# A change to a kernel

A Trainium2 kernel in raw Bass. Each change is traced through the code before it is run; then its result is given, and at the end why.

## The inputs

From the reference program:

~~~python
D_MODEL = 1024
BATCH = 1
SEQ = 1024
DEPTH = 1
DEC_BATCH = 8
DEC_SEQ = 1
PAST_LEN = 512
PAGE_SIZE = 128
N_META = 16
N_HEADS = 16
N_KV_HEADS = 4
HEAD_DIM = 64
ATTN_WIDTH = N_HEADS * HEAD_DIM
IDX_HEADS = 4
IDX_DIM = 64
TOP_K_MAX = 256
Q_BLOCK = 128
D_INNER = 2 * D_MODEL
SSD_HEAD_DIM = 64
SSD_HEADS = D_INNER // SSD_HEAD_DIM
SSD_GROUPS = 4
HEADS_PER_GROUP = SSD_HEADS // SSD_GROUPS
D_STATE = 128
CONV_W = 4
CONV_DIM = D_INNER + 2 * SSD_GROUPS * D_STATE
CHUNK = 128
D_FF = ((8 * D_MODEL // 3 + 127) // 128) * 128
EPS = 1e-6
IN_SPLITS = (ATTN_WIDTH, N_KV_HEADS * HEAD_DIM, N_KV_HEADS * HEAD_DIM, IDX_HEADS * IDX_DIM, IDX_DIM, IDX_HEADS,
             D_INNER, CONV_DIM, SSD_HEADS, D_MODEL, D_MODEL)
IN_COLS = sum(IN_SPLITS)
kernel_name = "hybrid_dsa_ssd_macaron_step"
~~~

The reference program's inputs, by name, type and shape:

~~~text
x_prompt: float32 [1, 1024, 1024]
x_sample: float32 [8, 1, 1024]
cache_k: float32 [1, 40, 128, 4, 64]
cache_v: float32 [1, 40, 128, 4, 64]
cache_kidx: float32 [1, 40, 128, 64]
state_ssm: float32 [1, 8, 32, 64, 128]
state_conv: float32 [1, 8, 3, 3072]
page_table: int32 [8, 4]
meta_tokens: float32 [16, 1024]
g_ffn1: float32 [1, 1024]
w_ffn1_gate: float32 [1, 1024, 2816]
w_ffn1_up: float32 [1, 1024, 2816]
w_ffn1_down: float32 [1, 2816, 1024]
g_mix: float32 [1, 1024]
w_in: float32 [1, 1024, 9060]
g_q: float32 [1, 64]
g_k: float32 [1, 64]
conv_w: float32 [1, 4, 3072]
conv_b: float32 [1, 3072]
dt_bias: float32 [1, 32]
a_log: float32 [1, 32]
d_skip: float32 [1, 32]
g_ssd_norm: float32 [1, 2048]
w_attn_out: float32 [1, 1024, 1024]
w_ssd_out: float32 [1, 2048, 1024]
w_o: float32 [1, 1024, 1024]
g_ffn2: float32 [1, 1024]
w_ffn2_gate: float32 [1, 1024, 2816]
w_ffn2_up: float32 [1, 1024, 2816]
w_ffn2_down: float32 [1, 2816, 1024]
~~~

## The kernel

This version passes the check below. Parts that the changes do not touch are left out, as marked.

~~~python
import functools
from contextlib import ExitStack
import concourse.bass as bass
from concourse import mybir
ALU = mybir.AluOpType
ACT = mybir.ActivationFunctionType
F32 = mybir.dt.float32
F32R = mybir.dt.float32r
BF16 = mybir.dt.bfloat16
I32 = mybir.dt.int32
U32 = mybir.dt.uint32
AX_X = mybir.AxisListType.X
P = 128
D = 1024
KD = D // P
META, SEQ, NS = 16, 1024, 8
# ... lines 17 to 21 left out
HD, NH, NKV = 64, 16, 4
# ... lines 23 to 26 left out
DI, DSTATE, SH, SG = 2048, 128, 32, 4
CONVD = DI + 2 * SG * DSTATE
# ... lines 29 to 50 left out
        self.eng, self.sem, self.n = eng, sem, 0
# ... lines 52 to 60 left out
def build(nc, A, O):
    ctx = ExitStack()
    with ctx:
        ctx.enter_context(nc.allow_non_contiguous_dma(reason="small parameter vectors"))
        def sem(name):
            return ctx.enter_context(nc.semaphore(name))
        BASE = 16512
# ... lines 68 to 187 left out
        NB = CONVD // P
        NXB = DI // P
# ... lines 190 to 193 left out
        rss = a.take("rss", [P, SG, NS])
# ... lines 195 to 230 left out
        NCH = 1 + SEQ // P
        ttok = at("ttok", [P, NCH, TF], F32, ki2_off)
# ... lines 233 to 241 left out
        bcD = nc.dram_tensor("bcD", (NS, 2 * SG * DSTATE), F32).ap()
        vnD = O["v_sample"]
        setA = ctx.enter_context(nc.psum_tensor("setA", [P, 3, 512], F32))
        setB = ctx.enter_context(nc.psum_tensor("setB", [P, 3, 512], F32))
        bankC = ctx.enter_context(nc.psum_tensor("bankC", [P, 512], F32))
        bankD = ctx.enter_context(nc.psum_tensor("bankD", [P, 512], F32))
        SETS = [setA, setB]
        CD = [bankC, bankD]
# ... lines 250 to 280 left out
        def dst_cols(slot, tile=None):
            return (wraw if tile is None else tile)[:, slot, :].rearrange("p (k n) -> p k n", k=KD)
        def load_tile(sp, n, half, slot, src, first=False):
# ... lines 284 to 287 left out
        def split_tile(pool, n, half, slot, used=None, hi=None, lo=None):
# ... lines 289 to 292 left out
            pool.tensor_tensor(dst_cols(slot, hi), dst_cols(slot), ones[:, :].unsqueeze(1).to_broadcast([P, KD, P]),
# ... lines 294 to 301 left out
        def gemm_tile(pe, n, q, slot, ready=None, free=True, between=None):
            pe.wait_ge(w_split, n + 1)
            for c, (o, w) in enumerate(CH):
# ... lines 305 to 308 left out
                for k in range(KD):
                    mm = products(pe, SETS[slot][:, c, 0:w], whi[:, slot, bass.ts(k, P)],
# ... lines 311 to 315 left out
        def gemm_pair(pe, n, q, ready, between=None):
            pe.wait_ge(w_split, n + 1)
            for c, (o, w) in enumerate(CH):
                if ready is not None:
                    pe.wait_ge(ready[0], ready[1] + c + 1)
                for j in range(2):
# ... lines 322 to 325 left out
                    for k in range(KD):
                        mm = products(pe, SETS[j][:, c, 0:w], whi[:, j, bass.ts(k, P)], wlo[:, j, bass.ts(k, P)],
# ... lines 328 to 331 left out
        def pool_consts(pool, ch):
            for t, val in ((ident, 0.0), (ones, 1.0), (blk, 0.0), (tri, 1.0), (delta8, 0.0), (hm, 0.0), (rep, 1.0),
                           (eps, EPS)):
                ch.run(pool.memset(t[tuple(slice(None) for _ in t.shape)], val))
# ... lines 336 to 350 left out
        for h in range(2):
            hs = slice(h * HD, (h + 1) * HD)
            PARAMS.append((gq[hs, :], A["g_q"][0].rearrange("(p a) -> p a", a=1)))
            PARAMS.append((gk[hs, :], A["g_k"][0].rearrange("(p a) -> p a", a=1)))
# ... lines 355 to 365 left out
        def act_rows(act):
# ... lines 367 to 371 left out
            for i, (dst, _, r0, n) in enumerate(ROWS):
                act.activation(dst[:, :], setB[:, 0, r0:r0 + n], ACT.Identity).then_inc(g1_loaded if i == 0 else rows_evac, 1)
            for h in range(2):
                hs = slice(h * HD, (h + 1) * HD)
                act.activation(dsk[hs, :], skips[hs, :].rearrange("p (k h) -> p k h", h=2)[:, :, h], ACT.Identity)\
                    .then_inc(rows_evac, 1)
            act.activation(cw[:, :, :], setB[:, 1, 0:NTAPS].rearrange("p (j k) -> p k j", j=4), ACT.Identity)\
# ... lines 379 to 403 left out
        def act_round(act, r, c):
            o, w = CH[c]
            for half in range(2):
                ks = slice(4 * half, 4 * half + 4)
                act.wait_ge(hf_done, 6 * r + 2 * c + half + 1)
                act.activation(hhi[:, ks, o:o + w], hf[:, ks, o:o + w], ACT.Identity).then_inc(hr_done, 1)
# ... lines 410 to 435 left out
        def dve_low(v, r, c):
            o, w = CH[c]
            for half in range(2):
                ks = slice(4 * half, 4 * half + 4)
# ... lines 440 to 561 left out
        def dve_down(v, f, i):
            for m in range(KD):
                for c, (o, w) in enumerate(CH):
                    u = 3 * m + c
                    v.wait_ge(down_done, i * 24 + (f * 24 * NI + u + 1))
                    v.scalar_tensor_tensor(X[:, m, o:o + w], CD[u % 2][:, 0:w], 0.5, X[:, m, o:o + w],
                                           ALU.mult, ALU.add).then_inc(down_evac, 1)
        def dve_ffn(v, f, ch):
# ... lines 570 to 576 left out
            for c, (o, w) in enumerate(CH):
                for m in range(KD):
# ... lines 579 to 584 left out
                    v.scalar_tensor_tensor(X[:, m, o:o + w], CD[u % 2][:, 0:w], 0.5, X[:, m, o:o + w],
                                           ALU.mult, ALU.add).then_inc(down_evac, 1)
# ... lines 587 to 629 left out
        def act_dt_store(act):
# ... lines 631 to 636 left out
            act.dma_start(tokD[META:L, :].rearrange("(c p) f -> p c f", p=P), ttok[:, 1:NCH, :]).then_inc(acs_stored, 16)
        def pe_dt_tokens(pe):
            pe.wait_ge(acs_ready, 1)
            pe.wait_ge(tok_evac, NT + 1)
            for c in range(NCH):
# ... lines 642 to 645 left out
                if c in (4, NCH - 1):
                    mm.then_inc(tt_done, 1)
        def dve_dt(v, ch):
            v.wait_ge(gemm_evac[1], 3 * ORD_IN + 3)
            v.tensor_scalar(dtT[:, :], dtT[:, :], dtb[:, 0:1], None, ALU.add).then_inc(dt_step, 1)
# ... lines 651 to 653 left out
            v.tensor_scalar(dl[:, :], dt_t[:, :], 1.0, None, ALU.add).then_inc(dt_step, 1)
            v.wait_ge(dt_step, 3)
            ch.run(v.tensor_scalar(de[:, :], dt_t[:, :], 1.0, -1.0, ALU.add, ALU.add))
            ch.run(v.tensor_scalar(dn[:, :], de[:, :], 0.0, None, ALU.is_equal))
            ch.run(v.tensor_tensor(de[:, :], de[:, :], dn[:, :], ALU.add))
            v.wait_ge(dt_exp, 3)
            ch.run(v.tensor_tensor(dl[:, :], dl[:, :], dn[:, :], ALU.add))
# ... lines 661 to 663 left out
            ch.run(v.scalar_tensor_tensor(dtT[:, :], dtT[:, :], 0.0, dl[:, :], ALU.max, ALU.add))
# ... lines 665 to 667 left out
            for c in range(NCH):
                o, w = tok0(c)
                ch.step(v.tensor_tensor_scan(acsT[:, o:o + w], de[:, o:o + w], dn[:, o:o + w], 0.0, ALU.mult, ALU.add))
            v.tensor_copy(acsT[:, L:T], dn[:, L:T]).then_inc(acs_ready, 1)
        def dve_dt_tokens(v):
            v.wait_ge(tt_done, 2)
            v.tensor_copy(ttok[:, 0:5, 0:2 * SH], bankC[:, 0:320].rearrange("p (c f) -> p c f", f=64)).then_inc(tt_evac, 1)
            v.tensor_copy(ttok[:, 5:NCH, 0:2 * SH], bankD[:, 0:(NCH - 5) * 64].rearrange("p (c f) -> p c f", f=64))\
# ... lines 676 to 721 left out
        def pe_in(pe):
# ... lines 723 to 740 left out
            def index_scores(slot):
                for u in range(*IDX_SLOT[slot]):
                    t, h, o = IDX_UNITS[u]
                    pe.wait_ge(*((idx_relu, u - 1) if u >= 2 else (nrt_done, NU - 1 + u)))
                    hs = slice((h % 2) * HD, (h % 2) * HD + HD)
                    qn, n = QROWS[t], min(512, WID[t] - o)
                    pe.matmul(CD[u % 2][0:qn, 0:n], qiT[hs, h // 2, t * P:t * P + qn], ki2[hs, o:o + n],
# ... lines 748 to 768 left out
        def act_in(act):
# ... lines 770 to 772 left out
            def head_square(u, j, c):
# ... lines 774 to 778 left out
                act.activation(nsq[:, u % 2, 0:w], SETS[j % 2][:, c, 0:w], ACT.Square).then_inc(nsq_done, 1)
# ... lines 780 to 798 left out
            for j, (dst, k) in enumerate(HEADS):
# ... lines 800 to 802 left out
                for c, (o, w) in enumerate(CH):
# ... lines 804 to 807 left out
                    act.activation(flat(dst, k)[0:rows, o:o + w], SETS[j % 2][0:rows, c, 0:w], ACT.Identity)\
# ... lines 809 to 826 left out
            for j in range(2):
                for c, (o, w) in enumerate(CH):
                    act.wait_ge(gemm_done[j], 3 * (ORD_IN + 8) + c + 1)
                    act.activation(spill2[:, j, o:o + w], SETS[j][:, c, 0:w], ACT.Silu).then_inc(gemm_evac[j], 1)
# ... lines 831 to 841 left out
            def raw(b):
# ... lines 843 to 846 left out
                for c, (o, w) in enumerate(CH):
                    act.wait_ge(gemm_done[j], 3 * (q + i) + c + 1)
                    if c == 2:
                        act.activation(rtail[:, b, :], SETS[j][:, c, w - 24:w], ACT.Identity)
                    act.activation(xraw[:, j, 4 + o:4 + o + w], SETS[j][:, c, 0:w], ACT.Identity)\
                        .then_inc(gemm_evac[j], 1)
                act.wait_ge(gemm_evac[j], 3 * (q + i) + 3)
                act.activation(cv[:, j, 0:L], xraw[:, j, 1:1 + L], ACT.Identity, scale=cw[:, b, 0:1],
# ... lines 855 to 872 left out
        def spill_tile_pair(act, dst, func, q, m, i):
            for j in range(2):
                act.wait_ge(slot_out[j], m * 16)
                for c, (o, w) in enumerate(CH):
                    act.wait_ge(gemm_done[j], q * 3 + c + 1)
                    act.activation(spill[:, j, o:o + w], SETS[j][:, c, 0:w], func).then_inc(gemm_evac[j], 1)
                act.wait_ge(gemm_evac[j], q * 3 + 3)
                act.dma_start(dst[bass.ds(i * 256 + j * P, P), :], spill[:, j, :]).then_inc(slot_out[j], 16)
        def dve_in(v, ch):
# ... lines 882 to 916 left out
            for u, (t, h, o) in enumerate(IDX_UNITS):
# ... lines 918 to 922 left out
                else:
                    v.wait_ge(idx_acc, u)
                    v.scalar_tensor_tensor(dst, relu[0:qn, u % 2, 0:n], wi9[0:qn, t, h:h + 1], dst,
                                           ALU.mult, ALU.add).then_inc(idx_acc, 1)
# ... lines 927 to 958 left out
            def conv(b):
# ... lines 960 to 962 left out
                for tap in range(1, 4):
                    if tap > 1:
                        v.wait_ge(conv_step, 2 * b + tap - 1)
                    ins = v.scalar_tensor_tensor(out, xraw[:, j, 1 + tap:1 + tap + L], cw[:, b, tap:tap + 1], out,
                                                 ALU.mult, ALU.add)
# ... lines 968 to 979 left out
        GW = DI // SG
        HG = SH // SG
        GB = GW // P
# ... lines 983 to 1030 left out
        hs_ = a.take("hs", [P, 2, NXB, DSTATE])
        smb = a.take("smb", [P, 2, NXB, NS])
        bx = at("bx", [P, 2, NXB, DSTATE], F32, R1 + XB)
        bcb = at("bcb", [P, 2, 2 * SG * DSTATE], F32, WHI + 8192)
        hT = at("hT", [P, DI], F32, mboff)
        diag = at("diag", [P, NXB, P], F32, kidxg_off)
# ... lines 1037 to 1045 left out
        KEYS = [(i, slice(0, P)) for i in range(2 * NKV)] + [(i, slice(P, L)) for i in range(2 * NKV)]
        def query_high(act, t):
            qn = QROWS[t]
            for h in range(2):
                hs = slice(h * HD, h * HD + HD)
                if t >= 2:
                    act.wait_ge(s_done, NH * (t - 1))
                act.activation(query_tile(hs, t, h), qT[hs, :, t * P:t * P + qn], ACT.Identity).then_inc(qs_hi, 1)
        def key_high(act, i, part):
            i, cs = KEYS[i + 2 * NKV * part]
            kv, h = i // 2, i % 2
            act.activation(k2hi[h * HD:h * HD + HD, kv, cs], kT[kv % 2 * HD:kv % 2 * HD + HD, kv // 2, cs],
                           ACT.Identity).then_inc(k2_hi, 1)
# ... lines 1059 to 1123 left out
        def pool_attn(pool, ch):
            def query_low(t):
                qn = QROWS[t]
                for h in range(2):
                    hs, other = slice(h * HD, h * HD + HD), slice((1 - h) * HD, (1 - h) * HD + HD)
                    pool.wait_ge(qs_hi, 2 * t + h + 1)
                    pool.tensor_tensor(query_tile(other, t, h), qT[hs, :, t * P:t * P + qn],
                                       query_tile(hs, t, h).bitcast(F32), ALU.subtract).then_inc(qs_ready, 1)
                    pool.wait_ge(qs_ready, 2 * t + h + 1)
            def taps():
# ... lines 1134 to 1138 left out
                for j, x_ in enumerate(srcs):
                    dst = xss if j == 0 else ctmp
                    pool.tensor_tensor(dst[:, :, :], x_, cw[:, :, j:j + 1].to_broadcast([P, NB, NS]), ALU.mult)\
# ... lines 1142 to 1144 left out
                    other = cb[:, :].unsqueeze(2).to_broadcast([P, NB, NS]) if j == 0 else ctmp[:, :, :]
                    pool.tensor_tensor(xss[:, :, :], xss[:, :, :], other, ALU.add).then_inc(cs_step, 1)
                    n += 1
                    pool.wait_ge(cs_step, n)
            def heads(x):
                return x.rearrange("p (g k) n -> p g k n", g=SG)
            def by_group(row, s):
                return bcb[:, s, row * SG * DSTATE:(row + 1) * SG * DSTATE].rearrange("p (g n) -> p g n", g=SG)\
                    .unsqueeze(2).to_broadcast([P, SG, GB, DSTATE])
            def sample_state(b):
                s = b % 2
                pool.wait_ge(h0_loaded[s], 16 * (b // 2) + 16)
                ch.step(pool.tensor_tensor(hs_[:, s, :, :], hs_[:, s, :, :],
                                           smb[:, 1, :, b:b + 1].to_broadcast([P, NXB, DSTATE]), ALU.mult))
# ... lines 1159 to 1161 left out
                ch.run(pool.tensor_tensor(heads(bx[:, s, :, :]), by_group(0, s),
                                          smb[:, 0, :, b].rearrange("p (g k) -> p g k", g=SG).unsqueeze(3)
                                          .to_broadcast([P, SG, GB, DSTATE]), ALU.mult))
                pool.tensor_tensor(hs_[:, s, :, :], hs_[:, s, :, :], bx[:, s, :, :], ALU.add).then_inc(hn_ready, 1)
# ... lines 1166 to 1182 left out
            dskb = dsk[:, :].unsqueeze(2).to_broadcast([P, NXB, NS])
            pool.wait_ge(ys_red, NS)
            ch.run(pool.tensor_tensor(ysr[:, :, :], xss[:, 0:NXB, :], dskb, ALU.mult))
            ch.run(pool.tensor_tensor(ys[:, :, :], ys[:, :, :], ysr[:, :, :], ALU.add))
# ... lines 1187 to 1190 left out
            pool.memset(hT[:, :], 0.0).then_inc(hT_zero, 1)
            pool.wait_ge(s_idx, NS)
            pool.tensor_tensor(diag[:, :, :], ident[:, :].unsqueeze(1).to_broadcast([P, NXB, P]),
                               dsk[:, :].unsqueeze(2).to_broadcast([P, NXB, P]), ALU.mult).then_inc(hT_zero, 1)
# ... lines 1195 to 1197 left out
        def pe_attn(pe):
# ... lines 1199 to 1210 left out
            def scores(u):
# ... lines 1212 to 1222 left out
                for i in range((min(WID[t], FULL) + 511) // 512):
                    n = min(512, WID[t] - 512 * i)
                    for k2 in (k2hi, k2lo):
                        mm = pe.matmul(SETS[u % 2][:, i, 0:n], query(u), k2[:, kv_of(u), 512 * i:512 * i + n],
# ... lines 1227 to 1243 left out
            def values(u):
# ... lines 1245 to 1254 left out
                for b in range(nb):
                    kn = min(P, WID[t] - b * P)
                    mm = pe.matmul(SETS[u % 2][:, 2, 256:256 + HD], ptT[0:kn, u % 2, b, :],
# ... lines 1258 to 1326 left out
            for b in range(NB):
                mm = pe.transpose(SETS[b // 12][0:24, b % 12 // 4, b % 4 * P:(b % 4 + 1) * P], rtail[:, b, :], ident[:, :])
# ... lines 1329 to 1351 left out
            for pg in range(PAGES):
                mm = pe.transpose(bankC[:, pg * P:(pg + 1) * P], ps_[:, pg * P:(pg + 1) * P], ident[:, :])
# ... lines 1354 to 1369 left out
        def act_attn(act):
            act.wait_ge(mb_ready, NT - 2)
            act.wait_ge(tail_done, 1)
            for i in range(2):
                act.activation(csT[:, 12 * i:12 * i + 12, :], CD[i][:, 0:288].rearrange("p (b c) -> p b c", c=24),
                               ACT.Identity).then_inc(tail_evac, 1)
            def outputs(t):
                for half in range(2):
                    act.wait_ge(ot_done, 2 * t + half + 1)
                    if t < NT - 1:
                        act.activation(qT[:, 4 * half:4 * half + 4, t * P:(t + 1) * P],
                                       CD[half][:, :].rearrange("p (k q) -> p k q", q=P), ACT.Identity).then_inc(ot_evac, 1)
                    else:
                        act.activation(qT[:, 4 * half:4 * half + 4, FULL:L],
                                       CD[half][:, 0:P].rearrange("p (g q) -> p g q", q=QP)[:, :, 0:LAST], ACT.Identity)\
# ... lines 1385 to 1397 left out
            for u, (t, pos) in enumerate(AU):
# ... lines 1399 to 1407 left out
                act.activation(ptT[:, u % 2, 0:nb, :], bankC[:, 0:nb * P].rearrange("p (b q) -> p b q", q=P), ACT.Identity)\
# ... lines 1409 to 1428 left out
            for t in range(NT + 1):
# ... lines 1430 to 1432 left out
                act.activation(dst, CD[t % 2][0:w, 0:256], ACT.Identity).then_inc(kt_evac, 1)
            act.wait_ge(tail_done, 2)
            for i in range(2):
                act.activation(tailtok[i][:, :], SETS[i][0:24, :, :].rearrange("p a b -> p (a b)"), ACT.Identity)\
                    .then_inc(tail_evac, 1)
            act.wait_ge(tail_evac, 5)
            for i in range(2):
                cs_ = slice(i * HC, (i + 1) * HC)
                act.dma_start(O["conv_prompt"][0, 0][:, cs_], tailtok[i][LAST - 3:LAST, :]).then_inc(tail_saved, 16)
                act.dma_start(O["conv_sample"][0, :, 2][:, cs_], tailtok[i][LAST:24, :]).then_inc(tail_saved, 16)
            for u in range(2 * NS):
# ... lines 1444 to 1447 left out
                act.activation(kgT[:, b % 2, c, :], CD[u % 2][:, :], ACT.Identity).then_inc(s_kTe, 1)
# ... lines 1449 to 1453 left out
        def dve_attn(v, ch):
            for j in range(2):
                v.wait_ge(slot_out[j], CONV_OUT0)
            def mask(u):
# ... lines 1458 to 1463 left out
                if t == NT - 1:
# ... lines 1465 to 1470 left out
                    v.tensor_tensor_reduce(smx[:, s, FULL:L], stail[:, pos, :], mb8[:, FULL:L], -(HD ** -0.5), 3e38,
                                           ALU.add, ALU.min, low).then_inc(tl_evac, 1)
                    v.wait_ge(tl_evac, pos + 2)
                v.wait_ge(s_done, u + 1)
                v.tensor_tensor_reduce(smx[:, s, 0:w], SETS[s][:, :, :].rearrange("p a b -> p (a b)")[:, 0:w],
                                       bias, -(HD ** -0.5), low, ALU.add, ALU.min, nmax[:, s:s + 1]).then_inc(s_masked, 1)
            def result(u):
# ... lines 1478 to 1486 left out
                v.tensor_scalar(otok[:, t % 2, col:col + HD], SETS[u % 2][:, 2, 256:256 + HD],
# ... lines 1488 to 1496 left out
            def key_low(i, part):
                i, cs = KEYS[i + 2 * NKV * part]
                kv, h = i // 2, i % 2
                hs = slice(kv % 2 * HD, kv % 2 * HD + HD)
                v.wait_ge(k2_hi, 2 * NKV * part + 2 * kv + 2)
                v.tensor_tensor(k2lo[h * HD:h * HD + HD, kv, cs], kT[hs, kv // 2, cs], k2hi[hs, kv, cs].bitcast(F32),
                                ALU.subtract).then_inc(k2_ready, 1)
            def sample_sum(b):
                v.wait_ge(ys_done, b + 1)
                v.tensor_reduce(ys[:, :, b], bx[:, b % 2, :, :], AX_X, ALU.add).then_inc(ys_red, 1)
# ... lines 1507 to 1541 left out
            for h in range(4):
                hs = slice((h % 2) * HD, (h % 2) * HD + HD)
                ch.step(v.tensor_tensor(qz[:, :, h * NS:(h + 1) * NS], delta8[hs, :, :],
                                        qis[hs, h // 2, :].unsqueeze(1).to_broadcast([HD, NS, NS]), ALU.mult))
# ... lines 1546 to 1549 left out
            for b in range(NS):
                for c in range(2):
                    r0 = b * NH + c * 8
                    ins = v.tensor_tensor(qzz[:, 2 * b + c, r0:r0 + 8].rearrange("p (g h) -> p g h", h=2),
                                          qT[:, 4 * c:4 * c + 4, L + b:L + b + 1].to_broadcast([P, 4, 2]),
                                          hm[:, :].unsqueeze(1).to_broadcast([P, 4, 2]), ALU.mult)
            ins.then_inc(s_rdy, 1)
            v.wait_ge(ys_ss, 1)
            v.tensor_reduce(rss[:, :, :], setB[:, 2, 384:512].rearrange("p (g k b) -> p g b k", g=SG, b=NS), AX_X,
                            ALU.add).then_inc(ys_ss, 1)
            for b in range(NS):
# ... lines 1561 to 1564 left out
                if b == 1:
                    v.tensor_tensor(wrow[:, :].rearrange("p (h b) -> p h b", h=4),
                                    ident[0:NS, 0:NS].unsqueeze(1).to_broadcast([NS, 4, NS]),
                                    kis[:, HD:68].unsqueeze(2).to_broadcast([NS, 4, NS]), ALU.mult).then_inc(s_rdy, 1)
# ... lines 1569 to 1584 left out
            ch.step(v.tensor_scalar(ss_[:, 0:PAST], setB[:, 0, :], -(HD ** -0.5), None, ALU.mult))
            ch.run(v.tensor_scalar(ss_[:, PAST:PAST + 1], setB[:, 1, 0:1], -(HD ** -0.5), None, ALU.mult))
            v.tensor_reduce(smn[:, 0:1], ss_[:, 0:PAST + 1], AX_X, ALU.min).then_inc(s_sc, 1)
            v.wait_ge(s_relu, 3)
            v.tensor_copy(pown[:, :], ps_[:, PAST:PAST + 1].to_broadcast([P, NS])).then_inc(s_exp, 1)
            ch.run(v.reciprocal(smn[:, 2:3], smn[:, 1:2]))
            v.wait_ge(s_pT, 1)
            v.wait_ge(s_zero, 1)
            for c in range(2):
                v.tensor_copy(ptZ[:, 2 * c:2 * c + 2, PW:].rearrange("p g (b r) -> p g b r", r=P)[:, :, :, 0:NH],
                              bankC[:, c * 256:(c + 1) * 256].rearrange("p (g b r) -> p g b r", g=2, r=NH)).then_inc(s_pTe, 1)
            v.wait_ge(s_pT, 2)
            v.tensor_tensor(pnZ[:, :], bankD[0:NS, 0:P], rep[:, :], ALU.mult).then_inc(s_pTe, 1)
            v.wait_ge(s_pv, 1)
            v.tensor_scalar(osum[:, :], setA[:, 0, 0:256], smn[:, 2:3], None, ALU.mult).then_inc(s_pTe, 1)
            v.wait_ge(s_pv, 2)
            for c in range(2):
                for hf in range(2):
                    hs = slice(hf * HD, hf * HD + HD)
                    ch.step(v.tensor_copy(qT[hs, 4 * c:4 * c + 4, L:T],
                                          setA[hs, 1, c * P:(c + 1) * P]
                                          .rearrange("p (b j h) -> p j b h", b=NS, h=2)[:, 4 * c:4 * c + 4, :, hf]))
            phase_over(v, 0)
        ABC0 = BASE + 32768
        xc = [at("xc0", [P, NB, P], F32, ABC0 + SH * P * 4), at("xc1", [P, NB, P], F32, BASE + SH * P * 4)]
        abc = [at("abc0", [P, SH, P], F32, ABC0), at("abc1", [P, SH, P], F32, BASE)]
        zc = at("zc", [P, 2, NXB, P], F32, mboff + DI * 4)
        sums = at("sums", [P, SG, T], F32, mboff + DI * 4 + 2 * NXB * P * 4)
        es = at("es", [P, 2, HG, P], F32, WHI)
        ce = at("ce", [P, 2, HG, P], F32, WHI + 2 * HG * P * 4)
        a = Region(AR, dtT_off - 1024 - AR)
        xdt = a.take("xdt", [P, 2, GW])
        xw = a.take("xw", [P, 2, GW])
        btok = a.take("btok", [P, 2, P])
        cbm = a.take("cbm", [P, 2, P])
        ysq = a.take("ysq", [P, 2, GB, P])
        tc = a.take("tc", [P, 2, TF])
        ed = a.take("ed", [P, 2, SH])
        cd = a.take("cd", [P, 2, SH])
        z_loaded = [sem("z_loaded0"), sem("z_loaded1")]
        chunk_loaded = [sem("chunk_loaded0"), sem("chunk_loaded1")]
        (front_done, seg_ready, seg_exp, ce_exp, ce_ready, xdt_ready, m_ready, xw_ready, y_done, st_done,
         hc_done, h_added, y2_ready, ysq_ready, ssq_done, ssq_copied, small_ready, small_exp, root_done,
         rstd_ready, rss_in) = (sem("ssd_" + n) for n in (
# ... lines 1629 to 1635 stand in the diff
            with eng.Fori(0, (NCH - 3) // 2) as i:
                step(i * 2 + 2, 0, i + 1, i * 2 + 3)
                step(i * 2 + 3, 1, i + 1, i * 2 + 4)
            step(NCH - 1, 0, NCH // 2, None)
        def wait_u(eng, s, c, g, back):
            if isinstance(c, int) and 4 * c + g + 1 - back <= 0:
                return
            eng.wait_ge(s, c * 4 + (g + 1 - back))
        def following(c, g, nxt):
            return (c, g + 1) if g < SG - 1 else (None if nxt is None else (nxt, 0))
        def before(c, g, back):
            if g >= back:
                return c, g - back
            if isinstance(c, int) and c == 0:
                return None
            return c - 1, g - back + SG
        def width(c):
            return META if isinstance(c, int) and c == 0 else P
        def slot_of(c, g, slot):
            return slot if g < SG - 1 else 1 - slot
        def sp_ssd(sp):
            def load_in(c, slot):
                o, w = tok0(c)
                ts = bass.ds(o, w)
                sp.dma_start(abc[slot][:, :, 0:w], acsD[:, ts].partition_broadcast(P)).then_inc(chunk_loaded[slot], 16)
                sp.dma_start(xc[slot][:, :, 0:w], xcD.rearrange("(b p) t -> p b t", p=P)[:, :, ts])\
                    .then_inc(chunk_loaded[slot], 16)
            def load_tok(c, slot):
                o, w = tok0(c)
                sp.dma_start(tc[0:w, slot, :], tokD[bass.ds(o, w), :]).then_inc(chunk_loaded[slot], 16)
            def load_z(c, slot):
                o, w = tok0(c)
                sp.dma_start(zc[:, slot, :, 0:w], zD.rearrange("(b p) t -> p b t", p=P)[:, :, bass.ds(o, w)])\
                    .then_inc(z_loaded[slot], 16)
            def store_rows(c, slot):
                o, w = tok0(c)
                sp.dma_start(sD.rearrange("(b p) t -> p b t", p=P)[:, :, bass.ds(o, w)], zc[:, slot, :, 0:w])\
                    .then_inc(slot_out[slot], 16)
            def turn(c, slot, used, nxt):
                sp.wait_ge(y2_ready, c * SG + SG)
                if nxt is not None:
                    load_in(nxt, slot)
                    load_tok(nxt, slot)
                store_rows(c, slot)
                if nxt is not None:
                    sp.wait_ge(ysq_ready, c * SG + SG)
                    sp.wait_ge(slot_out[slot], used * 16 + (SSD_OUT1 + 16))
                    load_z(nxt, slot)
            sp.wait_ge(s_sc, 2 * NS)
            load_in(0, 0)
            phase_over(sp, 0)
            load_tok(0, 0)
            load_z(0, 0)
            load_in(1, 1)
            load_tok(1, 1)
            load_z(1, 1)
            sp.wait_ge(ysr_ready, 1)
            sp.dma_start(sD.rearrange("(b p) t -> p b t", p=P)[:, :, L:T], ys[:, :, :]).then_inc(bc_stored, 16)
            load_ao(sp, 0)
            load_ao(sp, 1)
            turn(0, 0, 0, 2)
            with sp.Fori(0, (NCH - 3) // 2) as i:
                turn(i * 2 + 1, 1, i, i * 2 + 3)
                turn(i * 2 + 2, 0, i + 1, i * 2 + 4)
            turn(NCH - 2, 1, 0, None)
            turn(NCH - 1, 0, 0, None)
            load_ao(sp, 2)
        part_hi = sem("part_hi")
        part_ready = sem("part_ready")
        rs23 = at("rs23", [P, 2, T], F32, AR + 2 * XB)
        fin_st = at("fin_st", [P, NXB // 4, 4, P], F32, mboff + DI * 4 + NXB * P * 4)
        def load_ao(sp, m):
            ao = A["w_attn_out"][0].rearrange("(c h g p) n -> c h p g n", c=2, h=2, g=4)
            sp.wait_ge(w_split, TILE_AO + m - 1)
            for c in range(2):
                for h in range(2):
                    sp.dma_start(wraw[h * HD:(h + 1) * HD, m % 2, c * 512:(c + 1) * 512]
                                 .rearrange("p (g n) -> p g n", g=4), ao[c, h][:, :, m * P:(m + 1) * P])\
                        .then_inc(raw_loaded[m % 2], 16)
        def store_state(sp, m):
            sp.wait_ge(fin_evac, m + 1)
            sp.dma_start(O["ssm_prompt"][0, 0].rearrange("e p n -> (e p) n")[m * 512:(m + 1) * 512, :]
                         .rearrange("(b q) n -> q b n", q=P), fin_st[:, m, :, :]).then_inc(slot_out[0], 16)
        def pe_ssd(pe):
            def front(c, g, slot, used):
                w, s = width(c), g % 2
# ... lines 1722 to 1727 stand in the diff
                    mm = pe.transpose(SETS[s][0:w, 2, m * P:(m + 1) * P], xc[slot][:, GB * g + m, 0:w], ident[:, :])
                mm.then_inc(front_done, 1)
            def ssq(c, g):
                w, s = width(c), g % 2
                wait_u(pe, ysq_ready, c, g, 0)
                wait_u(pe, ssq_copied, c, g, 1)
                for m in range(GB):
                    mm = pe.matmul(bankD[:, 0:w], ones[:, :], ysq[:, s, m, 0:w], start=m == 0, stop=m == GB - 1)
                mm.then_inc(ssq_done, 1)
            def step(c, slot, used, nxt):
                w = width(c)
                for g in range(SG):
                    s = g % 2
                    n = following(c, g, nxt)
                    if n is not None:
                        front(n[0], n[1], slot_of(c, g, slot), used if g < SG - 1 or slot == 0 else used + 1)
                    two = before(c, g, 2)
                    if two is not None:
                        ssq(*two)
                    wait_u(pe, m_ready, c, g, 0)
                    wait_u(pe, ce_ready, c, g, 0)
                    wait_u(pe, h_added, c, g, SG)
# ... lines 1750 to 1759 stand in the diff
                            mm = pe.matmul(out, hT[:, (HG * g + e) * HD:(HG * g + e + 1) * HD], ce[:, s, e, 0:w],
# ... lines 1761 to 1766 stand in the diff
            front(0, 0, 0, 0)
            over_chunks(pe, step)
            ssq(NCH - 1, SG - 2)
            pe.wait_ge(y2_ready, 4 * NCH - 1)
            pe.wait_ge(h_added, 4 * NCH - 1)
            gemm_tile(pe, TILE_AO, ORD_AO, 0, ready=(part_ready, 0))
            ssq(NCH - 1, SG - 1)
            pe.wait_ge(y2_ready, 4 * NCH)
            pe.wait_ge(h_added, 4 * NCH)
            gemm_tile(pe, TILE_AO + 1, ORD_AO, 1)
            def final_state(m):
                if m == 1:
                    pe.wait_ge(ssq_copied, 4 * NCH)
                if m >= 2:
                    pe.wait_ge(fin_evac, m - 1)
                for k in range(4):
                    mm = pe.transpose(CD[m % 2][:, k * P:(k + 1) * P], hT[:, (4 * m + k) * P:(4 * m + k + 1) * P],
                                      ident[:, :])
                mm.then_inc(fin_done, 1)
            final_state(0)
            final_state(1)
            gemm_tile(pe, TILE_AO + 2, ORD_AO + 1, 0)
            final_state(2)
            final_state(3)
        def act_ssd(act):
            def exps(c, g, slot, used):
                w, s = width(c), g % 2
                hs = slice(HG * g, HG * g + HG)
                if g == 0:
                    act.wait_ge(chunk_loaded[slot], used * 48 + 48)
                    act.activation(cd[:, slot, :], abc[slot][:, :, w - 1], ACT.Exp)
                    act.wait_ge(small_ready, c + 1)
# ... lines 1799 to 1804 stand in the diff
                    ins = act.activation(es[0:w, s, e, 0:w], es[0:w, s, e, 0:w], ACT.Exp, bias=tc[0:w, slot, h:h + 1])
                ins.then_inc(seg_exp, 1)
            def square(c, g, slot):
                w, s = width(c), g % 2
                wait_u(act, y2_ready, c, g, 0)
                wait_u(act, ssq_done, c, g, 2)
                act.activation(ysq[:, s, :, 0:w], zc[:, slot, GB * g:GB * g + GB, 0:w], ACT.Square)\
                    .then_inc(ysq_ready, 1)
            def ssq_copy(c, g, slot):
                w = width(c)
                wait_u(act, ssq_done, c, g, 0)
                o, _ = tok0(c)
                act.activation(sums[:, g, o:o + w], bankD[:, 0:w], ACT.Identity).then_inc(ssq_copied, 1)
            def step(c, slot, used, nxt):
                w = width(c)
                for g in range(SG):
                    s = g % 2
                    n = following(c, g, nxt)
                    if n is not None:
                        exps(n[0], n[1], slot_of(c, g, slot), used if g < SG - 1 or slot == 0 else used + 1)
                    two, one = before(c, g, 2), before(c, g, 1)
                    if two is not None:
                        ssq_copy(*two, slot if g >= 2 else 1 - slot)
                    if one is not None:
                        square(*one, slot if g >= 1 else 1 - slot)
                    if n is not None and nxt is None and g >= 1:
                        part_high(g - 1, 4 * NCH - 4)
            def part_high(c, ys):
                o, w = CH[c]
                act.wait_ge(y_done, ys)
                act.activation(hhi[:, :, o:o + w], qT[:, :, o:o + w], ACT.Identity).then_inc(part_hi, 1)
            act.activation(sums[:, :, L:T], rss[:, :, :], ACT.Identity).then_inc(rss_in, 1)
            exps(0, 0, 0, 0)
            for c in range(NCH):
                step(c, c % 2, c // 2, c + 1 if c < NCH - 1 else None)
            part_high(2, 4 * NCH)
            ssq_copy(NCH - 1, SG - 2, 0)
            square(NCH - 1, SG - 1, 0)
            ssq_copy(NCH - 1, SG - 1, 0)
            act.wait_ge(ssq_copied, 4 * NCH)
            act.wait_ge(rss_in, 1)
            for h, dst in enumerate((sums[:, 0:2, :], rs23[:, :, :])):
                act.activation(dst, sums[:, 2 * h:2 * h + 2, :], ACT.Sqrt, bias=eps[:, 0:1], scale=1.0 / GW)\
                    .then_inc(root_done, 1)
        def pool_ssd(pool, ch):
            def scaled(c, g, slot):
                w, s = width(c), g % 2
                hs = slice(HG * g, HG * g + HG)
                wait_u(pool, ce_exp, c, g, 0)
                pool.tensor_tensor(ce[:, s, :, 0:w], ce[:, s, :, 0:w],
                                   xc[slot][:, NXB + SG + g, 0:w].unsqueeze(1).to_broadcast([P, HG, w]), ALU.mult)\
                    .then_inc(ce_ready, 1)
                wait_u(pool, xdt_ready, c, g, 0)
                if g == 0:
                    pool.wait_ge(small_exp, c + 1)
                wait_u(pool, st_done, c, g, 2)
                pool.tensor_tensor(xw[0:w, s, :].rearrange("p (e q) -> p e q", e=HG),
                                   xdt[0:w, s, :].rearrange("p (e q) -> p e q", e=HG),
                                   ed[0:w, slot, hs].unsqueeze(2).to_broadcast([w, HG, HD]), ALU.mult)\
                    .then_inc(xw_ready, 1)
            def step(c, slot, used, nxt):
                for g in range(SG):
                    n = following(c, g, nxt)
                    if n is not None:
# ... lines 1869 to 1878 stand in the diff
        def dve_ssd(v, ch):
            def seg(c, g, slot, used):
                w, s = width(c), g % 2
                if g == 0:
                    v.wait_ge(chunk_loaded[slot], used * 48 + 48)
                    v.tensor_tensor(ed[0:w, slot, :], abc[slot][0:w, :, w - 1], tc[0:w, slot, SH:2 * SH],
                                    ALU.subtract).then_inc(small_ready, 1)
                wait_u(v, y_done, c, g, 2)
                hs = slice(HG * g, HG * g + HG)
                v.tensor_tensor(es[0:w, s, :, 0:w], abc[slot][0:w, hs, 0:w],
                                tc[0:w, slot, SH + HG * g:SH + HG * g + HG].unsqueeze(2).to_broadcast([w, HG, w]), ALU.min)\
                    .then_inc(seg_ready, 1)
                wait_u(v, front_done, c, g, 0)
# ... lines 1892 to 1898 stand in the diff
                                tc[0:w, slot, HG * g:HG * g + HG].unsqueeze(2).to_broadcast([w, HG, HD]), ALU.mult)\
                    .then_inc(xdt_ready, 1)
            def weights(c, g, slot):
                w, s = width(c), g % 2
                wait_u(v, seg_exp, c, g, 0)
                wait_u(v, xdt_ready, c, g, 0)
                v.tensor_tensor(es[0:w, s, :, 0:w], es[0:w, s, :, 0:w],
                                cbm[0:w, s, 0:w].unsqueeze(1).to_broadcast([w, HG, w]), ALU.mult).then_inc(m_ready, 1)
            def gate(c, g, slot, used):
                w, s = width(c), g % 2
                wait_u(v, y_done, c, g, 0)
                if g == 0:
                    v.wait_ge(z_loaded[slot], used * 16 + 16)
# ... lines 1912 to 1922 stand in the diff
                    ns = slot_of(c, g, slot)
                    if n is not None:
                        seg(n[0], n[1], ns, used if g < SG - 1 or slot == 0 else used + 1)
# ... lines 1926 to 1932 stand in the diff
            seg(0, 0, 0, 0)
            weights(0, 0, 0)
            over_chunks(v, step)
            gate(NCH - 1, SG - 1, 0, NCH // 2)
            v.wait_ge(ce_exp, SG * NCH)
            v.wait_ge(ce_ready, SG * NCH)
            v.wait_ge(seg_ready, SG * NCH)
            for c, (o, w) in enumerate(CH):
                v.wait_ge(part_hi, c + 1)
# ... lines 1942 to 1948 stand in the diff
                    v.wait_ge(fin_done, m + 1)
                    v.tensor_copy(fin_st[:, m, :, :], CD[m % 2][:, :].rearrange("p (b n) -> p b n", n=P))\
                        .then_inc(fin_evac, 1)
                v.wait_ge(root_done, h + 1)
                v.reciprocal(t_, t_).then_inc(rstd_ready, 1)
        mixed = at("mixed", [P, KD, T], F32, R1)
        a = Region(AR, AEND - AR)
        sraw = a.take("sraw", [P, KD, T])
        acc = a.take("acc", [P, KD, T])
        gates = a.take("gates", [P, 3, 2, 352])
        xre = at("xre", [P, KD, T], F32, AR)
        yout = at("yout", [P, 2, D], F32, AR)
        sraw_loaded = sem("sraw_loaded")
        rows_ready = sem("rows_ready")
        gates_loaded = [sem(f"gates_loaded{c}") for c in range(3)]
        mix_ready = sem("mix_ready")
        y_T, y_evac = sem("y_T"), [sem("y_evac_dve"), sem("y_evac_act")]
        PART_ORD = [ORD_AO, ORD_SO, ORD_SO + 4, ORD_WO]
        def load_residual(sp, k):
            sp.dma_start(xre[:, k, :], xD[k * P:(k + 1) * P, :]).then_inc(sraw_loaded, 16)
        def sp_tail(sp):
            so = A["w_ssd_out"][0]
            load_ao(sp, 3)
            store_state(sp, 0)
            store_state(sp, 1)
            load_ao(sp, 4)
            store_state(sp, 2)
            store_state(sp, 3)
            load_ao(sp, 5)
            sp.wait_ge(bc_stored, 16 * (NB - NXB + 1))
            for i in range(2):
                sp.wait_ge(slot_out[i], Y_OUT0[i])
            sp.dma_start(sraw[:, :, :], sD[0:D, :].rearrange("(k p) t -> p k t", p=P)).then_inc(sraw_loaded, 16)
            load_ao(sp, 6)
            load_ao(sp, 7)
            for m in range(KD):
                load_tile(sp, TILE_SO + m, 0, m % 2, col_tile(so[0:D, :], m * P))
                if m == 1:
                    sp.wait_ge(part_ready, 6)
                    sp.dma_start(sraw[:, :, :], sD[D:2 * D, :].rearrange("(k p) t -> p k t", p=P)).then_inc(sraw_loaded, 16)
            for m in range(KD):
                load_tile(sp, TILE_SO + KD + m, 0, m % 2, col_tile(so[D:2 * D, :], m * P))
                if m == 1:
                    sp.wait_ge(part_ready, 9)
# ... lines 1993 to 2018 left out
        def pe_tail(pe):
# ... lines 2020 to 2030 left out
            for t in range(NT):
# ... lines 2032 to 2035 left out
                for k in range(KD):
                    mm = pe.transpose(SETS[t % 2][0:w, k // 4, k % 4 * P:(k % 4 + 1) * P], X[:, k, o:o + w], ident[:, :])
                mm.then_inc(y_T, 1)
        def act_high(act, s, src, c):
# ... lines 2040 to 2045 left out
            act.activation(hhi[:, :, o:o + w], src[:, :, o:o + w], ACT.Identity).then_inc(part_hi, 1)
        def dve_rows(v, s):
# ... lines 2048 to 2050 left out
            for c, (o, w) in enumerate(CH):
                for k in range(KD):
                    b = KD * (s - 1) + k
                    ins = v.scalar_tensor_tensor(sraw[:, k, o:o + w], sraw[:, k, o:o + w], gssd[:, b:b + 1],
                                                 r[:, k // GB, o:o + w], ALU.mult, ALU.mult)
# ... lines 2056 to 2061 left out
        def act_tail(act):
# ... lines 2063 to 2068 left out
            def evac(dst, s, i, c):
                o, w = CH[c]
                act.wait_ge(gemm_done[i % 2], 3 * (PART_ORD[s] + i // 2) + c + 1)
                act.activation(dst[:, i, o:o + w], SETS[i % 2][:, c, 0:w], ACT.Identity).then_inc(gemm_evac[i % 2], 1)
# ... lines 2073 to 2089 left out
        def y_copy(eng, half):
            for t in range(NT):
# ... lines 2092 to 2096 left out
                dst, src = yout[0:w, s, half * 512:(half + 1) * 512], SETS[s][0:w, half, :]
                ins = eng.tensor_copy(dst, src) if half == 0 else eng.activation(dst, src, ACT.Identity)
                ins.then_inc(y_evac[half], 1)
        def dve_tail(v, ch):
# ... lines 2101 to 2104 left out
            def mix(m, c):
                s = m % 2
                o, w = CH[c]
                cs = slice(o, o + w)
# ... lines 2109 to 2111 left out
                v.tensor_tensor(acc[:, m, cs], acc[:, m, cs], SETS[s][:, c, 0:w], ALU.add).then_inc(gemm_evac[s], 1)
                v.wait_ge(gemm_evac[s], 3 * (PART_ORD[2] + m // 2) + c + 1)
                ch.run(v.tensor_tensor(acc[:, m, cs], acc[:, m, cs], gates[:, c, 1, 0:w], ALU.mult))
                v.tensor_tensor(mixed[:, m, cs], mixed[:, m, cs], acc[:, m, cs], ALU.add).then_inc(mix_ready, 1)
# ... lines 2116 to 2122 left out
            def residual(m, c):
                o, w = CH[c]
                v.wait_ge(gemm_done[m % 2], 3 * (ORD_WO + m // 2) + c + 1)
                v.tensor_tensor(X[:, m, o:o + w], xre[:, m, o:o + w], SETS[m % 2][:, c, 0:w], ALU.add)\
# ... lines 2127 to 2244 left out
~~~

## The check

Each version is built for the chip and then run in the instruction-level simulator with its race detector on. The run must end, and the outputs must be finite and agree with the reference within bounds. A version can fail by a data race, a semaphore race, a deadlock, NaN or inf, wrong values, a read of memory that it has not written, or a refusal by the build. The simulator fills memory that was never written with NaN and refuses most reads of bytes that still belong to an earlier tile.

## Change 1, to the kernel above

~~~diff
--- before.py
+++ after.py
@@ -1629,7 +1629,9 @@
              "front", "seg", "seg_exp", "ce_exp", "ce", "xdt", "m", "xw", "y", "state", "h_decayed", "h_added",
              "y2", "ysq", "ssq", "ssq_copied", "small", "small_exp", "root", "rstd", "sample_sums"))
         Y_OUT0 = [SSD_OUT1 + 16 * (NCH // 2 + 1 + NXB // 4), SSD_OUT1 + 16 * (NCH // 2)]
+        btok_ready = sem("ssd_btok")
         fin_done, fin_evac = sem("state_T"), sem("state_T_evac")
+        HPOOL = HG // 2
         def over_chunks(eng, step):
             step(0, 0, 0, 1)
             step(1, 1, 0, 2)
@@ -1722,6 +1724,7 @@
                 if g == 0:
                     pe.wait_ge(chunk_loaded[slot], used * 48 + 48)
                 wait_u(pe, xdt_ready, c, g, 1)
+                wait_u(pe, btok_ready, c, g, 1)
                 pe.matmul(bankC[0:w, 0:w], xc[slot][:, NXB + g, 0:w], xc[slot][:, NXB + SG + g, 0:w], start=True, stop=True)
                 pe.transpose(bankC[0:w, P:2 * P], xc[slot][:, NXB + g, 0:w], ident[:, :])
                 for m in range(GB):
@@ -1750,10 +1753,9 @@
                     wait_u(pe, y2_ready, c, g, 2)
                     for e in range(HG):
                         m = e // 2
-                        if e % 2 == 0:
-                            pe.matmul(SETS[s][:, 0, m * P:m * P + w], diag[:, GB * g + m, :], xc[slot][:, GB * g + m, 0:w],
-                                      start=True, stop=False)
-                        out = SETS[s][(e % 2) * HD:(e % 2 + 1) * HD, 0, m * P:m * P + w]
+                        hs = slice((e % 2) * HD, (e % 2 + 1) * HD)
+                        out = SETS[s][hs, 0, m * P:m * P + w]
+                        pe.matmul(out, diag[:, GB * g + m, hs], xc[slot][:, GB * g + m, 0:w], start=True, stop=False)
                         head = isinstance(c, int) and c == 0
                         mm = pe.matmul(out, xdt[0:w, s, e * HD:(e + 1) * HD], es[0:w, s, e, 0:w], start=False, stop=head)
                         if not head:
@@ -1761,6 +1763,7 @@
                                            start=False, stop=True)
                     mm.then_inc(y_done, 1)
                     wait_u(pe, xw_ready, c, g, 0)
+                    wait_u(pe, btok_ready, c, g, 0)
                     wait_u(pe, h_added, c, g, 2)
                     pe.matmul(SETS[s][:, 1, :], btok[0:w, s, :], xw[0:w, s, :], start=True, stop=True).then_inc(st_done, 1)
             pe.wait_ge(hT_zero, 2)
@@ -1799,6 +1802,9 @@
                     act.activation(ed[0:w, slot, :], ed[0:w, slot, :], ACT.Exp).then_inc(small_exp, 1)
                 wait_u(act, y_done, c, g, 2)
                 act.activation(ce[:, s, :, 0:w], abc[slot][:, hs, 0:w], ACT.Exp).then_inc(ce_exp, 1)
+                wait_u(act, front_done, c, g, 0)
+                wait_u(act, st_done, c, g, 2)
+                act.activation(btok[0:w, s, :], bankC[0:w, P:2 * P], ACT.Identity).then_inc(btok_ready, 1)
                 wait_u(act, seg_ready, c, g, 0)
                 for e in range(HG):
                     h = 2 * SH + HG * g + e
@@ -1869,10 +1875,10 @@
                         scaled(n[0], n[1], slot_of(c, g, slot))
                     if nxt is None and g == SG - 1:
                         split_tile(pool, TILE_AO, raw_count(TILE_AO) + 3, 0, (y_done, 4 * NCH - 1))
-                    hh_ = hT[:, g * GW:(g + 1) * GW].rearrange("p (e q) -> p e q", e=HG)
+                    hh_ = hT[:, g * GW:g * GW + HPOOL * HD].rearrange("p (e q) -> p e q", e=HPOOL)
                     wait_u(pool, y_done, c, g, 0)
-                    pool.tensor_tensor(hh_, hh_, cd[:, slot, HG * g:HG * g + HG].unsqueeze(2).to_broadcast([P, HG, HD]),
-                                       ALU.mult).then_inc(hc_done, 1)
+                    pool.tensor_tensor(hh_, hh_, cd[:, slot, HG * g:HG * g + HPOOL].unsqueeze(2)
+                                       .to_broadcast([P, HPOOL, HD]), ALU.mult).then_inc(hc_done, 1)
             scaled(0, 0, 0)
             over_chunks(pool, step)
             split_tile(pool, TILE_AO + 1, raw_count(TILE_AO + 1) + 3, 1, (y_done, 4 * NCH))
@@ -1892,7 +1898,6 @@
                 wait_u(v, m_ready, c, g, 2)
                 wait_u(v, xw_ready, c, g, 2)
                 wait_u(v, st_done, c, g, 2)
-                v.tensor_copy(btok[0:w, s, :], bankC[0:w, P:2 * P])
                 v.tensor_tensor(cbm[0:w, s, 0:w], bankC[0:w, 0:w], tri[0:w, 0:w], ALU.mult)
                 v.tensor_tensor(xdt[0:w, s, :].rearrange("p (e q) -> p e q", e=HG),
                                 SETS[s][0:w, 2, :].rearrange("p (e q) -> p e q", e=HG),
@@ -1912,11 +1917,16 @@
                 bs = slice(GB * g, GB * g + GB)
                 v.tensor_tensor(zc[:, slot, bs, 0:w], SETS[s][:, 0, :].rearrange("p (b t) -> p b t", t=P)[:, :, 0:w],
                                 zc[:, slot, bs, 0:w], ALU.mult).then_inc(y2_ready, 1)
-            def state(c, g):
+            def state(c, g, slot):
                 wait_u(v, st_done, c, g, 0)
+                v.wait_ge(small_exp, c + 1)
+                for e in range(HPOOL, HG):
+                    hs = slice(g * GW + e * HD, g * GW + (e + 1) * HD)
+                    v.scalar_tensor_tensor(hT[:, hs], hT[:, hs], cd[:, slot, HG * g + e:HG * g + e + 1],
+                                           SETS[g % 2][:, 1, e * HD:(e + 1) * HD], ALU.mult, ALU.add)
                 wait_u(v, hc_done, c, g, 0)
-                hs = slice(g * GW, (g + 1) * GW)
-                v.tensor_tensor(hT[:, hs], hT[:, hs], SETS[g % 2][:, 1, :], ALU.add).then_inc(h_added, 1)
+                hs = slice(g * GW, g * GW + HPOOL * HD)
+                v.tensor_tensor(hT[:, hs], hT[:, hs], SETS[g % 2][:, 1, 0:HPOOL * HD], ALU.add).then_inc(h_added, 1)
             def step(c, slot, used, nxt):
                 for g in range(SG):
                     n = following(c, g, nxt)
@@ -1926,7 +1936,7 @@
                     one = before(c, g, 1)
                     if one is not None:
                         gate(*one, slot if g else 1 - slot, used if g or slot == 1 else used - 1)
-                        state(*one)
+                        state(*one, slot if g else 1 - slot)
                     if n is not None:
                         weights(n[0], n[1], ns)
             v.wait_ge(hT_zero, 1)
@@ -1942,7 +1952,7 @@
                 v.tensor_tensor(hlo[:, :, o:o + w], qT[:, :, o:o + w], hhi[:, :, o:o + w].bitcast(F32),
                                 ALU.subtract).then_inc(part_ready, 1)
                 if c == 0:
-                    state(NCH - 1, SG - 1)
+                    state(NCH - 1, SG - 1, 0)
             v.wait_ge(slot_out[1], Y_OUT0[1])
             for h, t_ in enumerate((sums[:, 0:2, :], rs23[:, :, :])):
                 for m in (2 * h, 2 * h + 1):
~~~

### Trace

1. Hunks in order.
- Hunk 1: new semaphore `btok_ready`; `HPOOL = HG // 2` = 4 (HG = 32/4 = 8, GW = 512, GB = 4, NCH = 9).
- Hunk 2: PE `front` gains `wait_u(pe, btok_ready, c, g, 1)` before writing `bankC`.
- Hunk 3: the `diag` matmul into `SETS[s][:, 0]` is split into 64-partition halves, each with `start=True`.
- Hunk 4: the PE state matmul gains `wait_u(pe, btok_ready, c, g, 0)`.
- Hunk 5: ACT `exps` copies `bankC[0:w, P:2*P]` to `btok[0:w, s]`, after `front_done` and `st_done`.
- Hunk 6: Pool decays only heads 0 to 3 of each group of `hT`.
- Hunk 7: the DVE copy into `btok` is removed.
- Hunks 8 to 10: DVE `state` takes `slot`, decays and adds heads 4 to 7 itself, reading `cd` and `SETS[g%2][:, 1]`; callers pass `slot`.

2. Counting. With u = 4c+g, `wait_u(eng, s, c, g, back)` waits for s >= u+1-back. `exps` runs once per unit, u = 0 to 35, so `btok_ready` ends at 36. `front(u)` needs `btok_ready >= u`, the copy of u-1. The state matmul of u needs u+1; the last, u = 35, needs 36, which is reached. One engine increments it, by one each, so each value names one copy.

3. Deadlock from the new waits? PE order: `front(0)`, then per step u: `front(u+1)`, `ssq(u-2)`, y(u), state matmul(u). ACT order: `exps(0)`, then per step: `exps(u+1)`, `ssq_copy(u-2)`, `square(u-1)`. The copy in `exps(u+1)` needs `front(u+1)` and `st_done >= u` (state matmul u-1, earlier on PE). `front(u+1)` needs copy u and `xdt_ready >= u+1`, from DVE `seg(u)`, which needs `front(u)`, `weights(u-2)`, `xw(u-2)` and `st_done(u-2)`. All point backwards. `ssq(u-2)` needs `square(u-2)` from ACT step u-1, which follows `exps(u)` and needs `gate(u-2)`, after `seg(u)` on DVE. y(u) needs `m_ready` from `weights(u)`, after `seg_exp(u)` in `exps(u)`. For u = 0: `front(0)` skips the wait (0+0+1-1 <= 0), the copy follows `front_done >= 1`, `front(1)` follows the copy. No cycle turns up.

4. `btok` itself. Written by ACT for unit u in slot u%2; the last reader of that slot is the state matmul u-2, closed by `wait_u(act, st_done, c, g, 2)`. The reader waits `btok_ready` back 0. The removed DVE copy carried no wait or increment of its own. `ACT.Identity` from fp32 PSUM to fp32 SBUF is legal. The overwrite of `bankC` by `front(u+1)` is held by hunk 2.

5. `bankC` now has two readers: can they overlap? `bankC` is `[P, 512]` fp32, 2 KiB per partition, one bank. ACT reads columns 128 to 255 after `wait_u(act, front_done, c, g, 0)` and `st_done` back 2. DVE `seg` reads `bankC[0:w, 0:w]` in the `cbm` product after `wait_u(v, front_done, c, g, 0)`, `m_ready`, `xw_ready` and `st_done` back 2. For u = 0: both wait `front_done >= 1`, and the back-2 waits are skipped. DVE has no wait on `btok_ready`. ACT's `seg_ready` wait stands after the copy, and `seg_ready` is raised before the `cbm` product anyway. `small_ready` likewise comes before both reads, and `small_exp` is raised before the copy. Both engines are released by the same increment onto partitions 0 to 15 of one bank. For u = 5 (c = 1, g = 1, w = 128): both wait `front_done >= 6` and `st_done >= 4`; DVE's `m_ready >= 4` implies only `exps(3)`, not the copy in `exps(5)`. The Trainium skill, "PSUM — Partial Sum Buffer", states that two engines on one bank × quadrant at once collide, ScalarE read with VectorE read included, even at disjoint columns. Before the change DVE alone read this bank in these lines. This is an unordered ScalarE and VectorE pair on one bank in every unit, a bank conflict.

6. Hunk 3, written-bits. The same page states that `first_mm` clears bits over the bank for the quadrants written. e = 0: partitions 0 to 63, columns 0..w, start, then two accumulations, complete. e = 1: partitions 64 to 127, other quadrants. e = 2: partitions 0 to 63, columns 128.., clears bits of the finished group e = 0, whose data stays. Shapes: `diag[:, GB*g+m, hs]` is [128, 64], the moving operand [128, w], output [64, w], which equals the matching half of the former product. All matmuls contract from partition 0, so no differing row tiles share the bank. Values are unchanged.

7. `hT` heads 4 to 7 on DVE. PE reads `hT` of group g in y(u); DVE writes after `st_done >= u+1`, and the state matmul is issued after y(u). The Trainium skill, "TensorE: Matmul & The Clock Gate", states that matmuls complete in program order, so y(u) is done. The next read, y(u+4), waits `h_added` back SG, raised by the final add, the last instruction of `state`; the old `btok` copy relied on a later DVE increment (`xdt_ready`) in the same way. The columns of the five instructions are disjoint: for g = 1, 768 to 1023 and 512 to 767. Against `state(u-4)` on the same columns, the chain `h_added`, y(u), `st_done` orders them. Pool's half is covered by `hc_done`. The result h·cd + state matches the old one; `SETS[.][:, 1]` is the single PSUM input, and `cd` starts at partition 0 like `hT`.

8. `cd` read by DVE, after write. `cd[:, slot]` is written by the first activation in `exps(c, 0)`; `small_exp` is raised by the later `ed` activation. For `state(c-1, 3)` the wait is `small_exp >= c`, with slot `1 - slot`, the slot of chunk c-1. The last call passes 0, and chunk 8 has slot 0. The indices agree.

9. `cd` overwritten by `exps(c+2, 0)`. It waits `chunk_loaded`, whose load waits `y2_ready >= c*4+4`, i.e. `gate(c, 3)`, which precedes `state(c, 3)`; that line does not close it. But `exps(c+2, 0)` follows `exps(c+1, 3)` on ACT, which waits `seg_ready` of (c+1, 3). DVE issues `seg(c+1, 3)` in step (c+1, 2), after `state(c, 3)` in step (c+1, 0), and `weights` and `gate` increments lie between. ACT also waits `y_done` of (c+1, 1), whose PE step follows the state matmul of (c+1, 1-1)... more directly, the state matmul of (c+1, 1) waits `h_added` back 2, which is `state(c, 3)`, and ACT's copy in `exps(c+1, 3)` waits `st_done` back 2, that very matmul. The overwrite is ordered.

10. Space: one more semaphore, no new buffer. The total cannot be formed from the printed lines.

11. Weighing. Counts, slots, accumulation groups and `hT` updates close. The open finding is step 5: the ACT copy and the DVE `cbm` product read `bankC` with nothing between them, from unit 0 on, released by the same `front_done` value. The uncertainty is whether the detector reports a read against a read at disjoint columns, or only when the two overlap in time; with 36 units an overlap is likely. The forecast is a data race by PSUM bank conflict.

Verdict before the run: it fails with a data race (chance of passing: 30 in 100).

### Result

The version failed with a data race.

~~~text
PsumBankConflict: PSUM bank conflict (core 0): Activation READ(bankC) and the earlier DVE READ(bankC) both use PSUM bank 6, partitions 0-31, and nothing orders them: the earlier instruction is DVE instruction #1963 and engine Activation is only synchronized with DVE instructions through #1961.
Prior Instruction I-19553 : DVE TensorTensor wait:S[ssd_front]>=1 out=[dt.float32@cbm_185_set:[[256, 16], [1, 16]]] in=[dt.float32@bankC_set:[[512, 16], [1, 16]], dt.float32@tri_58_set:[[128, 16], [1, 16]]] op=AluOpType.mult 
Current Instruction I-15049 : ACT Activation wait:S[ssd_front]>=1 out=[dt.float32@btok_184_set:[[256, 16], [1, 128]]] in=[dt.float32@bankC_set+128:[[512, 16], [1, 128]], 0, 1, 0] func=ActivationFunctionType.Identity  update:S[ssd_btok]++1
~~~

## Trying a fix

Step 5 found this. In the message, DVE #1963 is the `cbm` product and the Activation is the new `btok` copy, both waiting `ssd_front>=1` on bank 6. Synchronisation only through #1961 leaves the product unordered. The product must wait for `btok_ready`, back 0.

~~~diff
--- before.py
+++ after.py
@@ -1899,4 +1899,5 @@
                 wait_u(v, xw_ready, c, g, 2)
                 wait_u(v, st_done, c, g, 2)
+                wait_u(v, btok_ready, c, g, 0)
                 v.tensor_tensor(cbm[0:w, s, 0:w], bankC[0:w, 0:w], tri[0:w, 0:w], ALU.mult)
                 v.tensor_tensor(xdt[0:w, s, :].rearrange("p (e q) -> p e q", e=HG),
~~~

The wait puts ACT's read before DVE's in all 36 units, and PE's `front` already waits for both. The new risk is a deadlock, but `small_ready` and `seg_ready` are raised above the new wait. The copy of unit u otherwise needs `front_done`, `st_done` of u-2 and ACT work on units up to u-1, all behind `seg(u)`. A fault that the first one hid in the `hT` or `cd` handover is possible but did not show in the count. Chance of passing: 88 in 100.

The patched version passed the check.

The run confirms that `wait_u(v, btok_ready, c, g, 0)` closes the conflict without a deadlock; it was not run on a chip. The patch cures the fault. The two reads now stand one after the other, as the rule demands; the wait also holds the `xdt` product, which reads another bank, behind ACT's copy. Another place is ACT, with a wait for `xdt_ready` before the copy.

## Why change 1 failed

The deciding rule comes from the Trainium skill, "PSUM — Partial Sum Buffer": two engines on one bank × 32-partition quadrant at once collide, read against read and at disjoint columns included. In the kernel before the change both reads stood on DVE, whose instructions run in queue order.

A chip would be harmed whenever the reads overlap: that page reports status 1004 and wrong data for colliding readers (not run on this kernel).

The trace in hindsight. Step 5 decided it, naming the exact pair, unit 0 and the shared `front_done >= 1`. The "two accumulations" of step 6 hold only from chunk 1 on: in chunk 0 `head` is true, the `hT` matmul is skipped and one accumulation ends the group. The result settles the doubt of step 11: the checker reports a read against a read at disjoint columns, on missing order alone. The trace named no second fault, and the run of the patched version showed none. Steps 7 and 8 rested on a later increment of one engine covering its earlier instruction, with no skill page cited for DVE or ACT; the patched version keeps those lines, which settles them for the simulator only. Step 9 closed on ACT's `st_done` wait before the copy, which the patched version keeps. Step 10 could not form its total from the printed lines.

To carry over. When a PSUM access moves from one engine to another, list every other engine's access to that bank and quadrant, reads and disjoint columns included, and find the waits, direct or through a third engine, that order each pair. Two waits on the same producer increment order neither reader against the other.
